# A change to a kernel

A Trainium2 kernel in Tile for eight cores. Each change is traced through the code before it is run; then its result is given, and at the end why.

## The inputs

From the reference program:

~~~python
D_MODEL = 1024
BATCH = 1
SEQ = 256
DEPTH = 2
HEAD_DIM = 64
MIX_WIDTH = 768
MEM_HEADS = 4
MEM_WIDTH = MEM_HEADS * HEAD_DIM
N_MEM = 256
A_Q_HEADS = MIX_WIDTH // HEAD_DIM
A_KV_HEADS = 4
A_GROUP = A_Q_HEADS // A_KV_HEADS
WINDOW = 128
BLOCK = 128
B_HEADS = MIX_WIDTH // (2 * HEAD_DIM)
B_VDIM = 2 * HEAD_DIM
Q_BLOCK = 128
D_FF = 3584
N_EXPERTS = 8
TOP_K = 2
MOE_BLOCK = 128
EPS = 1e-6
NEG_INF = -1e30
N_EVEN = (DEPTH + 1) // 2
N_ODD = DEPTH // 2
A_QW = A_Q_HEADS * HEAD_DIM
A_KVW = A_KV_HEADS * HEAD_DIM
A_IN = A_QW + 2 * A_KVW + MEM_WIDTH
B_IN = 3 * MIX_WIDTH + MEM_WIDTH
OUT_IN = MIX_WIDTH + MEM_WIDTH
kernel_name = 'hybrid_swa_diffattn_memory_moe_encoder'
_drawn_inputs = setup_float32
def setup_float32(seed: int = 0) -> dict:
    key = jax.random.key(0)
    ks = jax.random.split(key, 20)
    f32 = jnp.float32
    def w(k, shape, fan_in):
        return jax.random.normal(k, shape, f32) * fan_in ** -0.5
    x = jax.random.normal(ks[0], (BATCH, SEQ, D_MODEL), f32)
    mem = jax.random.normal(ks[1], (BATCH, N_MEM, D_MODEL), f32)
    norm_g = 1.0 + 0.05 * jax.random.normal(ks[2], (DEPTH, 4, D_MODEL), f32)
    mem_norm_g = 1.0 + 0.05 * jax.random.normal(ks[3], (D_MODEL,), f32)
    w_mem_kv = w(ks[4], (D_MODEL, 2 * MEM_WIDTH), D_MODEL)
    a_w_in = w(ks[5], (N_EVEN, D_MODEL, A_IN), D_MODEL)
    a_sink = 0.5 * jax.random.normal(ks[6], (N_EVEN, A_Q_HEADS), f32)
    a_w_out = w(ks[7], (N_EVEN, OUT_IN, D_MODEL), OUT_IN)
    b_w_in = w(ks[8], (N_ODD, D_MODEL, B_IN), D_MODEL)
    b_lambda = 0.1 * jax.random.normal(ks[9], (N_ODD, 4, HEAD_DIM), f32)
    b_subln_g = 1.0 + 0.05 * jax.random.normal(ks[10], (N_ODD, B_VDIM), f32)
    b_w_out = w(ks[11], (N_ODD, OUT_IN, D_MODEL), OUT_IN)
    ffn_w_gate = w(ks[12], (N_EVEN, D_MODEL, D_FF), D_MODEL)
    ffn_w_up = w(ks[13], (N_EVEN, D_MODEL, D_FF), D_MODEL)
    ffn_w_down = w(ks[14], (N_EVEN, D_FF, D_MODEL), D_FF)
    moe_w_router = w(ks[15], (N_ODD, D_MODEL, N_EXPERTS), D_MODEL)
    moe_w_gate = w(ks[16], (N_ODD, N_EXPERTS, D_MODEL, D_FF), D_MODEL)
    moe_w_up = w(ks[17], (N_ODD, N_EXPERTS, D_MODEL, D_FF), D_MODEL)
    moe_w_down = w(ks[18], (N_ODD, N_EXPERTS, D_FF, D_MODEL), D_FF)
    return {'x': x, 'mem': mem, 'norm_g': norm_g, 'mem_norm_g': mem_norm_g, 'w_mem_kv': w_mem_kv,
            'a_w_in': a_w_in, 'a_sink': a_sink, 'a_w_out': a_w_out,
            'b_w_in': b_w_in, 'b_lambda': b_lambda, 'b_subln_g': b_subln_g, 'b_w_out': b_w_out,
            'ffn_w_gate': ffn_w_gate, 'ffn_w_up': ffn_w_up, 'ffn_w_down': ffn_w_down,
            'moe_w_router': moe_w_router, 'moe_w_gate': moe_w_gate, 'moe_w_up': moe_w_up, 'moe_w_down': moe_w_down}
def setup_float32(seed=0):
    import zlib
    import numpy as np
    out = dict(_drawn_inputs(seed))
    spreads = {}
    factors = {}
    for name, (base, spread) in spreads.items():
        noise = np.random.default_rng([zlib.crc32(name.encode()), seed]).standard_normal(out[name].shape)
        drawn = base * np.exp(spread * noise) if base else spread * noise
        out[name] = jnp.asarray(drawn.astype(out[name].dtype))
    for name, factor in factors.items():
        out[name] = (out[name] * factor).astype(out[name].dtype)
    return out
def setup_inputs():
    return {k: jnp.asarray(v).astype(jnp.bfloat16) for k, v in setup_float32(0).items()}
~~~

## The kernel

This version passes the check below. Parts that the changes do not touch are left out, as marked.

~~~python
import math
import numpy as np
from concourse import bass, mybir
from concourse import dve_ops
from concourse.masks import make_identity
F32 = mybir.dt.float32
BF = mybir.dt.bfloat16
HF = mybir.dt.float16
ACT = mybir.ActivationFunctionType
ALU = mybir.AluOpType
AX = mybir.AxisListType
ds = bass.ds
G8 = [list(range(8))]
# ... lines 14 to 46 left out
def kernel(tc, ins, outs):
    nc = tc.nc
    out = outs[0]
    V, S, P, T, SY = nc.vector, nc.scalar, nc.gpsimd, nc.tensor, nc.sync
# ... lines 51 to 56 left out
    ET = mybir.EngineType
    with ExitStack() as es:
        cst = es.enter_context(tc.sbuf_pool(name="cst", bufs=1))
        sb = es.enter_context(tc.sbuf_pool(name="sb", bufs=1))
        wp = es.enter_context(tc.sbuf_pool(name="wp", bufs=NBUF))
        psp = es.enter_context(tc.psum_pool(name="psp", bufs=1))
        es.enter_context(tc.manual_schedule(engines={ET.PE, ET.SP, ET.Activation, ET.DVE, ET.Pool}))
        def ps(tag, shape, dt=F32):
            return psp.tile(shape, dt, name=f"ps_{tag}", tag=f"bank{tag}")
        def t(shape, dt, name, tag=None, pool=None, bufs=None):
            kw = {}
            if tag:
                kw["tag"] = tag
            if bufs:
                kw["bufs"] = bufs
            return (pool or sb).tile(shape, dt, name=name, **kw)
# ... lines 73 to 76 left out
        xt = t([128, 2, 1024], BF, "xt", "A")
        mt = t([128, 2, 1024], BF, "mt", "B")
        gst = t([80, 128], BF, "gst", pool=cst)
        SY.dma_start(out=xt[:, 0, :], in_=x_v[:, 0, :])
        S.dma_start(out=gst[0:64, :], in_=ins["norm_g"][:, :, :].rearrange("l n (c p) -> (l n c) p", p=128))
        SY.dma_start(out=xt[:, 1, :], in_=x_v[:, 1, :])
        S.dma_start(out=gst[64:72, :], in_=ins["mem_norm_g"][:].rearrange("(c p) -> c p", p=128))
        S.dma_start(out=gst[72:73, :], in_=ins["b_subln_g"][:, :])
# ... lines 85 to 89 left out
        wa = t([128, 8, 384], BF, "wa", "W6")
        wv = t([128, 8, 64], BF, "wv")
        SY.dma_start(out=wa[:, :, 0:192], in_=aw[:, :, ds(grp * 192, 192)])
        SY.dma_start(out=wa[:, :, 256:320], in_=aw[:, :, ds(grp * 64 + 768, 64)])
        SY.dma_start(out=wa[:, :, 192:256], in_=aw[:, :, ds(grp * 64 + 1280, 64)])
        ct = t([128, 8], F32, "ct", pool=cst)
        SY.dma_start(out=ct[:], in_=ct_d[ds(pid, 1), :, :].rearrange("o p f -> (o p) f"))
        d0 = t([128, 256], BF, "d0", pool=cst)
        SY.dma_start(out=d0[:], in_=dist0_d[ds(blk, 1), :, :].rearrange("o p f -> (o p) f"))
        sinkb = t([128, 3], BF, "sinkb", pool=cst)
        SY.dma_start(out=sinkb[:], in_=ins["a_sink"][:, ds(grp * 3, 3)].partition_broadcast(128).rearrange("p o f -> p (o f)"))
        SY.dma_start(out=mt[:, 0, :], in_=m_v[:, 0, :])
        SY.dma_start(out=mt[:, 1, :], in_=m_v[:, 1, :])
        SY.dma_start(out=wv[:], in_=aw[:, :, ds(grp * 64 + 1024, 64)])
        mw = ins["w_mem_kv"].rearrange("(c p) f -> p c f", p=128)
        wmk = t([128, 8, 64], BF, "wmk")
        wmv = t([128, 8, 64], BF, "wmv")
        SY.dma_start(out=wmk[:], in_=mw[:, :, ds(grp * 64, 64)])
        SY.dma_start(out=wmv[:], in_=mw[:, :, ds(grp * 64 + 256, 64)])
        wo = t([128, 2, 1024], BF, "wo", "G")
        SY.dma_start(out=wo[:, 0, :], in_=ins["a_w_out"][0, ds(grp * 192, 128), :])
        SY.dma_start(out=wo[0:64, 1, :], in_=ins["a_w_out"][0, ds(grp * 192 + 128, 64), :])
        SY.dma_start(out=wo[64:128, 1, :], in_=ins["a_w_out"][0, ds(grp * 64 + 768, 64), :])
        d1 = t([128, 2, 256], BF, "d1", pool=cst)
        SY.dma_start(out=d1[:], in_=dist1_d[:, :, :])
        lamb = t([128, 4, 64], BF, "lamb", pool=cst)
        SY.dma_start(out=lamb[:], in_=ins["b_lambda"][0].partition_broadcast(128))
        stream = []
        pads = []
        def zero_pads():
            while pads:
                P.memset(pads.pop()[64:128, 3, :], 0.0)
        def piece(dst, src):
            stream.append((dst, src))
        def feed(n, after=None):
            for _ in range(n):
                if not stream:
                    return
                d, s_ = stream.pop(0)
                i = SY.dma_start(out=d, in_=s_)
                if after is not None:
                    dep(i, after)
# ... lines 132 to 141 stand in the diff
            piece(wd[0:64, 3, :], d[384:448, :])
            piece(wd[:, 0:2, :], d[0:256, :].rearrange("(k p) d -> p k d", p=128))
            piece(wd[:, 2, :], d[256:384, :])
            return wt, wd
        fw, fwd = queue_expert(ins["ffn_w_gate"][0], ins["ffn_w_up"][0], ins["ffn_w_down"][0])
        feed(7)
        bw = ins["b_w_in"][0].rearrange("(c p) f -> p c f", p=128)
        ismem = pid // 6
        midx = (pid - 6) * ismem
        wm1 = t([128, 8, 256], BF, "wm1", "H0")
        mcol = nc.snap(midx * 128, min_val=0, max_val=128)
        piece(wm1[:, :, 0:128], mw[:, :, ds(mcol, 128)])
        piece(wm1[:, :, 128:256], mw[:, :, ds(mcol + 256, 128)])
        wb = t([128, 8, 384], BF, "wb", "W6")
        hidx = nc.snap(pid * (1 - ismem) * 128, min_val=0, max_val=640)
        piece(wb[:, :, 0:128], bw[:, :, ds(nc.snap(pid * 128 + ismem * 1536, min_val=0, max_val=2432), 128)])
        piece(wb[:, :, 128:256], bw[:, :, ds(hidx + 768, 128)])
        piece(wb[:, :, 256:384], bw[:, :, ds(hidx + 1536, 128)])
        wbo = t([128, 1024], BF, "wbo")
        piece(wbo[:], ins["b_w_out"][0])
# ... lines 162 to 168 stand in the diff
        P.memset(onesf[:], 1.0)
        epst = t([128, 1], F32, "epst", pool=cst)
        P.memset(epst[:], EPS)
        identh = t([128, 128], HF, "identh", pool=cst)
        P.tensor_copy(identh[:], ident[:])
        wz = t([128, 512], BF, "wz", pool=cst)
        V.memset(wz[:], 0.0)
        onesb = t([128, 128], BF, "onesb", pool=cst)
        V.memset(onesb[:], 1.0 / 1024)
        ones128 = t([128, 128], BF, "ones128", pool=cst)
        V.memset(ones128[:], 1.0 / 128)
        def warm(n, bank, cols=512):
            if n <= 0:
                return
            w = ps(bank, [128, 512])
            for i in range(n):
                T.matmul(w[:, 0:cols], onesb[:], wz[:, 0:cols], start=True, stop=True)
        warm(W0, 7)
        gps = ps(0, [128, 80], BF)
        T.transpose(gps[:, 0:73], gst[0:73, :], ident[0:73, 0:73])
# ... lines 189 to 192 left out
        scr = t([128, 1024], BF, "scr", "H2")
        ss = t([128, 4], F32, "ss", pool=cst)
        rs = t([128, 4], F32, "rs", pool=cst)
        xgT = t([128, 8, 256], HF, "xgT", "C")
        mgT = t([128, 8, 256], HF, "mgT", "D")
        xres = t([128, 8, 2, 16], F32, "xres")
        def stats(src, i, col):
            S.activation(scr[:], src[:, i, :], ACT.Square, accum_out=ss[:, col:col + 1])
        def trans(src, i, dst, gc, bank, res):
            tp = ps(bank, [128, 8, 128], BF)
            for c in range(8):
                T.transpose(tp[:, c, :], src[:, i, c * 128:(c + 1) * 128], ident[:])
            if gc is None:
                V.tensor_copy(dst[:, :, i * 128:(i + 1) * 128], tp[:])
            else:
                V.tensor_tensor(dst[:, :, i * 128:(i + 1) * 128], tp[:], gc.unsqueeze(2).to_broadcast([128, 8, 128]), ALU.mult)
            if res:
                V.tensor_copy(xres[:, :, i, :], tp[:, :, ds(pid * 16, 16)])
        def rstd(dst, src, scale, n=128):
            S.activation(dst, src, ACT.Ln, bias=epst[0:n, 0:1], scale=scale)
            S.activation(dst, dst, ACT.Exp, scale=-0.5)
        rB = t([128, 2, 256], F32, "rB")
        dg = t([128, 2, 128], F32, "dg", "dgx")
        def rbcast(s_, bank):
            rps = ps(bank, [128, 256])
            for i in range(2):
                V.tensor_scalar(dg[:, i, :], ident[:], rs[:, 2 * s_ + i:2 * s_ + i + 1], None, ALU.mult)
                T.matmul(rps[:, i * 128:(i + 1) * 128], onesf[:], dg[:, i, :], start=True, stop=True)
            V.tensor_copy(rB[:, s_, :], rps[:])
# ... lines 222 to 226 left out
        warm(W1, 7)
# ... lines 228 to 236 left out
        bias0 = t([128, 4, 256], F32, "bias0", "F")
# ... lines 238 to 273 left out
        def scores(n, bias, st_, st2, pe_, nm_, sm_, src, init):
            V.custom_op(dve_ops.TENSOR_TENSOR_REDUCE_ADD_MIN, out=st_, in0=src, in1=bias, s0=init, s1=-1.0, accum_out=nm_)
            S.activation(pe_, st2, ACT.Exp, scale=-1.0, bias=nm_, accum_out=sm_)
# ... lines 277 to 287 left out
        mkT = t([128, 256], HF, "mkT", "mm")
        V.tensor_tensor(mkT[64:128, :], mkps[64:128, :], rB[64:128, 1, :], ALU.mult)
# ... lines 290 to 296 left out
        for i in range(2):
            S.activation(vt[:, i, :], vps[:, i, :], ACT.Copy, scale=rs[:, i:i + 1])
        def norm_t(hp):
            V.reciprocal(rd[:, 2 * hp:2 * hp + 2], sm[:, 2 * hp:2 * hp + 2])
            for h in (2 * hp, 2 * hp + 1):
                V.tensor_scalar(dgr[:, h, :], identh[:], rd[:, h:h + 1], None, ALU.mult)
# ... lines 303 to 308 left out
        S.copy(pT[:, 0:2], ptp[:])
# ... lines 310 to 314 left out
        for i in range(2):
            S.activation(mvt[:, i, :], mvps[:, i, :], ACT.Copy, scale=rs[:, 2 + i:3 + i])
        ptp = norm_t(1)
        S.copy(pT[:, 2], ptp[:, 0])
# ... lines 319 to 326 left out
        V.tensor_copy(mixT[:], ops0[:])
        osend = t([128, 8, 8, 16], HF, "osend", "K1")
        for half in range(2):
            op = ps(6 + half, [128, 4, 128])
            for cc in range(4):
                c = half * 4 + cc
                for k in range(2):
# ... lines 334 to 351 stand in the diff
        for i in range(2):
            V.tensor_tensor(lscr[:, i, :], lamb[:, 2 * i, :], lamb[:, 2 * i + 1, :], ALU.mult)
            V.reduce_sum(lsum[:, i:i + 1], lscr[:, i, :], axis=AX.X)
        S.activation(lsum[:], lsum[:], ACT.Exp)
        lam_init = 0.8 - 0.6 * math.exp(-0.3)
        nlam = t([128, 1], F32, "nlam", pool=cst)
        V.tensor_tensor(nlam[:], lsum[:, 1:2], lsum[:, 0:1], ALU.subtract)
        V.tensor_scalar(nlam[:], nlam[:], lam_init, ct[:, 4:5], ALU.subtract, ALU.mult)
        hf = t([128, 1], F32, "hf", pool=cst)
        V.tensor_scalar(hf[:], ct[:, 4:5], -0.5, None, ALU.mult)
        gsub = t([128, 1], F32, "gsub", pool=cst)
        V.tensor_scalar(gsub[:], gT[:, 72:73], 1.0 - lam_init, ct[:, 4:5], ALU.mult, ALU.mult)
        V.tensor_tensor(gsub[:], gsub[:], ct[:, 5:6], ALU.add)
        def rms_stat(src_cbt, nm):
            sq = t([128, 8, 2, 16], BF, f"sq{nm}", "sq", bufs=2)
            S.activation(sq[:], src_cbt, ACT.Square)
            warm(WS, 7)
            mp = ps(1, [128, 32])
            for c in range(8):
                T.matmul(mp[:], onesb[:], sq[:, c, :, :].rearrange("p b t -> p (b t)"), start=(c == 0), stop=(c == 7))
            r = t([128, 32], F32, f"r{nm}", "rr", bufs=2)
# ... lines 373 to 376 left out
        def post_norm(o_cbt, l, n, xin, nm, dt=F32):
            u = t([128, 8, 2, 16], F32, f"u{nm}", "u", bufs=2)
            V.tensor_tensor(u[:], o_cbt, gbc(l, n), ALU.mult)
            r = rms_stat(o_cbt, nm)
            warm(WP, 7)
            V.tensor_tensor(u[:], u[:], r, ALU.mult)
            xo = t([128, 8, 2, 16], dt, f"x{nm}", "xo" if dt == F32 else "h4b", bufs=3 if dt == F32 else 1)
            V.tensor_tensor(xo[:], u[:], xin[:], ALU.add)
            return xo
        def pre_norm(xin, l, n, nm, dt=HF):
            r = rms_stat(xin[:], nm)
            warm(WQ, 7)
            u = t([128, 8, 2, 16], F32, f"u{nm}", "u", bufs=2)
# ... lines 390 to 407 stand in the diff
        hid = t([128, 4, 256], HF, "hid", "K1")
        V.memset(hid[64:128, 3, :], 0.0)
        sg = t([128, 4, 256], F32, "sg", "A")
        big = t([128, 8, 8, 32], HF, "fsend", "B")
        fb = [ps(2 + i, [128, 2, 256]) for i in range(4)]
# ... lines 413 to 447 stand in the diff
        kmp = ps(4, [128, 256])
        for c in range(8):
            T.matmul(kmp[:], wm1s[:, c, 0:128], mgT[:, c, :], start=(c == 0), stop=(c == 7))
        V.scalar_tensor_tensor(km[:], kmp[:], ct[:, 5:6], rB[:, 1, :], ALU.mult, ALU.mult)
        vmp = ps(5, [128, 2, 128])
        for i in range(2):
            for c in range(8):
                T.matmul(vmp[:, i, :], mgT[:, c, i * 128:(i + 1) * 128], wm1s[:, c, 128:256], start=(c == 0), stop=(c == 7))
        for i in range(2):
            for a in range(2):
                V.tensor_scalar(vm[:, a, i, a * 64:a * 64 + 64], vmp[:, i, a * 64:a * 64 + 64], rs[:, 2 + i:3 + i], ct[:, 5:6], ALU.mult, ALU.mult)
        bias1 = t([128, 2, 256], F32, "bias1", pool=cst)
        P.tensor_scalar(bias1[:], d1[:], ct[:, 3:4], None, ALU.mult)
# ... lines 461 to 491 stand in the diff
                T.matmul(s1[a][:, qb, :], q1[a * 64:a * 64 + 64, qb * 128:(qb + 1) * 128], k1[a * 64:a * 64 + 64, :], start=True, stop=True)
        v1s = t([128, 256], HF, "v1s", "mm")
        S.copy(v1s[:], v1t[:])
        v1p = ps(7, [128, 2, 128], HF)
        for i in range(2):
            T.transpose(v1p[:, i, :], v1s[:, i * 128:(i + 1) * 128], identh[:])
        vab = t([128, 2, 2, 128], HF, "vab")
        st1 = t([128, 2, 2, 256], F32, "st1", "A")
# ... lines 500 to 502 left out
        pe1 = t([128, 2, 2, 256], HF, "pe1", "H1")
# ... lines 504 to 508 left out
        V.scalar_tensor_tensor(vab[:, 0], v1p[:], ct[:, 4:5], vm[:, 0], ALU.mult, ALU.add)
# ... lines 510 to 512 left out
        def norm1(qb):
            for a in range(2):
                i = qb * 2 + a
                V.reciprocal(rd1[:, i:i + 1], sm1[:, i:i + 1])
                V.tensor_scalar(dgr1[:, i, :], identh[:], rd1[:, i:i + 1], None, ALU.mult)
# ... lines 518 to 520 left out
        V.scalar_tensor_tensor(vab[:, 1], v1p[:], nlam[:, 0:1], vm[:, 1], ALU.mult, ALU.add)
        S.copy(pT1[:, 0], tps[0][:])
        norm1(1)
        V.tensor_copy(pT1[:, 1, 0], tps[1][:, 0])
        S.copy(pT1[:, 1, 1], tps[1][:, 1])
# ... lines 526 to 529 left out
        sq1 = t([128, 256], BF, "sq1")
        S.activation(sq1[:], o1p[:].rearrange("p a b -> p (a b)"), ACT.Square)
        ms1 = ps(1, [128, 256])
        T.matmul(ms1[:], ones128[:], sq1[:], start=True, stop=True)
        og1 = t([128, 256], F32, "og1", "km")
        V.tensor_scalar(og1[:], o1p[:].rearrange("p a b -> p (a b)"), gsub[:, 0:1], None, ALU.mult)
        r1 = t([128, 256], F32, "r1", "dgx")
        S.activation(r1[:], ms1[:], ACT.Ln, bias=epst[:, 0:1])
        S.activation(r1[:], r1[:], ACT.Exp, scale=hf[:, 0:1])
# ... lines 539 to 547 stand in the diff
        P.iota(io8[:], pattern=[[1, 8]], base=0, channel_multiplier=0, allow_small_or_imprecise_dtypes=True)
        io = t([128, 256], BF, "io", pool=cst)
        P.iota(io[:], pattern=[[1, 256]], base=0, channel_multiplier=0, allow_small_or_imprecise_dtypes=True)
        tri = t([128, 2, 128], BF, "tri", pool=cst)
        P.memset(tri[:], 1.0)
# ... lines 553 to 559 stand in the diff
        u4 = t([128, 8, 2, 16], F32, "u6", "u", bufs=2)
        V.tensor_tensor(u4[:], x3[:], gbc(1, 2), ALU.mult)
        mp = ps(1, [128, 32])
        for c in range(8):
            T.matmul(mp[:], onesb[:], sq[:, c, :, :].rearrange("p b t -> p (b t)"), start=(c == 0), stop=(c == 7))
        mpt = ps(4, [32, 1])
        for c in range(8):
            T.matmul(mpt[:], sq[:, c, :, :].rearrange("p b t -> p (b t)"), onesb[:, 0:1], start=(c == 0), stop=(c == 7))
# ... lines 568 to 570 left out
        r4 = t([128, 32], F32, "r6", "rr", bufs=2)
# ... lines 572 to 583 left out
        V.tensor_scalar(ma[:], io8[:], if8[:, 0:1], None, ALU.is_equal)
        h4b = t([128, 8, 2, 16], HF, "h4b")
        V.tensor_tensor(h4b[:], u4[:], r4[:].rearrange("p (b t) -> p b t", b=2).unsqueeze(1).to_broadcast([128, 8, 2, 16]), ALU.mult)
        row = t([32, 1032], HF, "row", "K1")
        tp = ps(3, [32, 8, 128], HF)
        for c in range(8):
            T.transpose(tp[:, c, :], h4b[:, c, :, :].rearrange("p b t -> p (b t)"), identh[:])
        V.scalar_tensor_tensor(ma[:], io8[:], if8[:, 1:2], ma[:], ALU.is_equal, ALU.add)
        nm = t([32, 1], F32, "nm")
        V.tensor_scalar(nm[:], m8[:, 0:1], rt[:, 0:1], -1.0, ALU.mult, ALU.mult)
        ex = t([32, 8], F32, "ex")
        S.activation(ex[:], lgs[:], ACT.Exp, bias=nm[:, 0:1], scale=rt[:, 0:1])
        S.copy(row[:, 0:512], tp[:, 0:4].rearrange("p c d -> p (c d)"))
        gsum = t([32, 1], F32, "gsum")
        V.tensor_tensor(ex[:], ex[:], ma[:], ALU.mult)
# ... lines 599 to 673 stand in the diff
                for j in range(7):
                    o = pa[:, j, :] if j < 3 else pb[:, j - 3, :]
                    for c in range(8):
# ... lines 677 to 684 stand in the diff
                V.tensor_tensor(hid[64:128, 0:3, :], pb[0:64, 1:4, :], sg[64:128, 0:3, :], ALU.mult)
                hids[e] = hid
            yss = {}
            def down(e, wd):
                ys = t([128, 2, 512], HF, "ys", "ys", bufs=2)
                for hf in range(2):
# ... lines 691 to 697 stand in the diff
                    for i in range(4):
                        yp[i] = ps(i, [128, 2, 8, 32])
                for c in range(8):
                    T.matmul(yp[c // 2][:, c % 2], yss[e][:, c // 4, (c % 4) * 128:(c % 4 + 1) * 128], cT[:, e].rearrange("p b t -> p (b t)"),
                             start=(e == 0 and c % 2 == 0), stop=(e == 7 and c % 2 == 1))
# ... lines 703 to 739 stand in the diff
            comb(7)
            for i in range(4):
                for b in range(2):
                    dst = ysend[:, :, 2 * i:2 * i + 2, b * 16:(b + 1) * 16].rearrange("p s c t -> p c s t")
                    src = yp[i][:].rearrange("p c x y -> p c (x y)")[:, :, b * 128:(b + 1) * 128].rearrange("p c (s t) -> p c s t", s=8)
                    if first:
                        (V.tensor_copy if i % 2 == 0 else S.copy)(dst, src)
                    else:
                        V.tensor_tensor(dst, src, dst, ALU.add)
        moe_pass(0, True)
# ... lines 750 to 758 stand in the diff
        for c in range(8):
            T.transpose(tp[:, c, :], xb[:, c, :, :].rearrange("p b t -> p (b t)"), ident[:])
        orow = t([32, 1024], BF, "orow", "K1")
        V.tensor_copy(orow[:, 0:512], tp[:, 0:4].rearrange("p c d -> p (c d)"))
# ... lines 763 to 770 stand in the diff
~~~

## The check

Each version is built for the chip and then run in the instruction-level simulator with its race detector on. The run must end, and the outputs must be finite and agree with the reference within bounds. A version can fail by a data race, a semaphore race, a deadlock, NaN or inf, wrong values, a read of memory that it has not written, or a refusal by the build. The simulator fills memory that was never written with NaN and refuses most reads of bytes that still belong to an earlier tile. Tile gives a tile its slot at its first write; tiles of one tag take their slots in the order in which the code first writes them, while other ready work may be reordered; a deadlock over slots is found when the kernel is built. The race detector takes semaphore waits and drains, with what follows from them, as order. Queue order serves between TensorE's matmuls and transposes, except in the row-tile case below; on another engine it does not order a compute instruction's write after an earlier compute instruction's read, whatever the distance. It also counts as data races, when nothing orders them, two engines on one PSUM bank and 32-partition quadrant, reads included; two matmuls from different row tiles of one tiling mode into one bank and quadrant; and two Pool instructions in which different Q7 cores both read or both write the same 16 partitions, the cores being counted from each operand's start partition. A wait on an engine's compute instruction covers its earlier compute instructions. Most reads of SBUF or PSUM bytes last written under another tensor's name are refused, padding included.

## Change 1, to the kernel above

~~~diff
--- before.py
+++ after.py
@@ -132,10 +132,13 @@
                     after = None
         def gu_view(w):
             return w.rearrange("(c p) f -> p c f", p=128)
-        def queue_expert(g, u, d):
+        def queue_expert(g, u, d, fill=False):
             wt = wp.tile([128, 8, 896], BF, name="wgu", tag="gu")
             wd = wp.tile([128, 4, 1024], BF, name="wdn", tag="wd")
-            pads.append(wd)
+            if fill:
+                piece(wd[64:128, 3, :], d[384:448, :])
+            else:
+                pads.append(wd)
             for o, w in ((0, g), (448, u)):
                 for hf in range(2):
                     piece(wt[:, 4 * hf:4 * hf + 4, o:o + 448], gu_view(w)[:, 4 * hf:4 * hf + 4, :])
@@ -162,7 +165,7 @@
         wr = t([128, 8, 8], BF, "wr", pool=cst)
         piece(wr[:], ins["moe_w_router"][0].rearrange("(c p) e -> p c e", p=128))
         gw, uw, dw = ins["moe_w_gate"][0], ins["moe_w_up"][0], ins["moe_w_down"][0]
-        experts = [queue_expert(gw[e], uw[e], dw[e]) for e in range(NPRE)]
+        experts = [queue_expert(gw[e], uw[e], dw[e]) for e in range(NPRE - 1)]
         ident = t([128, 128], BF, "ident", pool=cst)
         make_identity(nc, ident[:])
         onesf = t([128, 128], F32, "onesf", pool=cst)
@@ -334,18 +337,22 @@
                     T.matmul(op[:, cc, :], wo[:, k, c * 128:(c + 1) * 128], mixT[:, k, :], start=(k == 0), stop=(k == 1))
             dst = osend[:, :, half * 4:half * 4 + 4, :].rearrange("p s c t -> p c s t")
             src = op[:].rearrange("p c (s t) -> p c s t", s=8)
-            (V.tensor_copy if half == 0 else S.copy)(dst, src)
-        orecv = t([128, 8, 128], HF, "orecv", "H1")
+            fl = (V.tensor_copy if half == 0 else S.copy)(dst, src)
+        orecv = t([128, 8, 8, 16], HF, "orecv", "H1")
+        def exchange(pairs, **pat):
+            with tc.collective(replica_groups=G8, shared_outs=[d for d, _ in pairs], sems=len(pairs)) as cc:
+                ns = [cc.remote_dma_broadcast_einops(d, s_, remote_sem=cc.sems[i], **pat) for i, (d, s_) in enumerate(pairs)]
+                for i, (d, _) in enumerate(pairs):
+                    cc.wait_inc(cc.sems[i], ns[i], acquire=[d])
         def a2a(dst, src):
-            with tc.collective(replica_groups=G8, shared_outs=[dst], sems=1) as cc:
-                n = cc.remote_dma_broadcast_einops(dst, src, remote_sem=cc.sems[0], rearrange="R p S f -> S p R f")
-                return cc.wait_inc(cc.sems[0], n, acquire=[dst])
-        def allgather(dst, src, pat="R p f -> S p R f"):
-            with tc.collective(replica_groups=G8, shared_outs=[dst], sems=1) as cc:
-                n = cc.remote_dma_broadcast_einops(dst, src, remote_sem=cc.sems[0], repeat=pat)
-                return cc.wait_inc(cc.sems[0], n, acquire=[dst])
-        a2a(orecv[:], osend[:].rearrange("p s c t -> p s (c t)"))
+            exchange([(dst[:, :, 4 * h:4 * h + 4, :].rearrange("p r c n -> p r (c n)"), src[:, :, 4 * h:4 * h + 4, :].rearrange("p r c n -> p r (c n)"))
+                      for h in range(2)], rearrange="R p S f -> S p R f")
+        def allgather(dst, src):
+            exchange([(dst[:, :, 4 * h:4 * h + 4, :].rearrange("p r c n -> p r (c n)"), src[:, 4 * h:4 * h + 4].rearrange("p c b t -> p (c b t)"))
+                      for h in range(2)], repeat="R p f -> S p R f")
+        a2a(orecv, osend)
         feed(NF1)
+        feed(NF2, fl)
         warm(4, 7)
         lscr = t([128, 2, 64], F32, "lscr", pool=cst)
         lsum = t([128, 2], F32, "lsum", pool=cst)
@@ -390,18 +397,19 @@
             V.tensor_tensor(u[:], xin[:], gbc(l, n), ALU.mult)
             h = t([128, 8, 2, 16], dt, f"h{nm}", "h", bufs=2)
             return h, V.tensor_tensor(h[:], u[:], r, ALU.mult), u, r
-        o1 = ps(0, [128, 2, 8, 16])
-        for g in range(4):
-            last = T.matmul(o1[:].rearrange("p b c t -> p (b c t)"), identh[:],
-                            orecv[:, 2 * g:2 * g + 2, :].rearrange("p b f -> p (b f)"), start=(g == 0), stop=(g == 3))
-        feed(NF2, last)
-        x1 = post_norm(o1[:].rearrange("p b c t -> p c b t"), 0, 1, xres, "1")
+        o1 = ps(0, [128, 8, 2, 16])
+        for h in range(2):
+            for g in range(4):
+                last = T.matmul(o1[:, 4 * h:4 * h + 4].rearrange("p c b t -> p b c t"), identh[:],
+                                orecv[:, 2 * g:2 * g + 2, 4 * h:4 * h + 4, :], start=(g == 0), stop=(g == 3))
+        x1 = post_norm(o1[:], 0, 1, xres, "1")
         h1, hi, _, _ = pre_norm(x1, 0, 2, "2")
         S.preload_act_table_set("silu_and_others")
         wm1s = t([128, 8, 256], HF, "wm1s", "H3")
         V.tensor_tensor(wm1s[:], wm1[:], gmem.unsqueeze(2).to_broadcast([128, 8, 256]), ALU.mult)
         hT = t([128, 8, 8, 32], HF, "hT", "C")
-        allgather(hT[:].rearrange("p r c n -> p r (c n)"), h1[:].rearrange("p c b t -> p (c b t)"))
+        allgather(hT, h1)
+        feed(NF3, hi)
         warm(WX, 7)
         def sw_mul(hid, sg, pa, k):
             pass
@@ -413,35 +421,50 @@
         def blkp(j):
             return fb[j // 2][:, j % 2, :]
         first = None
-        for j in [3, 0, 4, 1, 5, 2, 6]:
-            for c in range(8):
-                mm = T.matmul(blkp(j), fw[:, c, j * 128:(j + 1) * 128], hT[:, :, c, :], start=(c == 0), stop=(c == 7))
+        for h in range(2):
+            for j in (3, 0, 4, 6):
+                for c in range(4 * h, 4 * h + 4):
+                    mm = T.matmul(blkp(j), fw[:, c, j * 128:(j + 1) * 128], hT[:, :, c, :], start=(c == 0), stop=(c == 7))
                 if first is None:
                     first = mm
-                    feed(NF3, first)
+        for j in (3, 0, 4, 1, 5, 2):
+            if j in (1, 5, 2):
+                for c in range(8):
+                    T.matmul(blkp(j), fw[:, c, j * 128:(j + 1) * 128], hT[:, :, c, :], start=(c == 0), stop=(c == 7))
             if j < 4:
                 n = 64 if j == 3 else 128
                 S.activation(sg[0:n, j, :], blkp(j)[0:n], ACT.Silu)
+                if j == 3:
+                    V.tensor_tensor(hid[0:64, 3, :], blkp(6)[64:128], sg[0:64, 3, :], ALU.mult)
+                if j == 2:
+                    V.tensor_tensor(hid[0:64, 2, :], blkp(5)[64:128], sg[0:64, 2, :], ALU.mult)
+                    V.tensor_tensor(hid[64:128, 2, :], blkp(6)[0:64], sg[64:128, 2, :], ALU.mult)
             else:
                 k = j - 4
                 V.tensor_tensor(hid[0:64, k, :], blkp(3 + k)[64:128], sg[0:64, k, :], ALU.mult)
                 V.tensor_tensor(hid[64:128, k, :], blkp(4 + k)[0:64], sg[64:128, k, :], ALU.mult)
-                if k == 2:
-                    V.tensor_tensor(hid[0:64, 3, :], blkp(6)[64:128], sg[0:64, 3, :], ALU.mult)
         S.preload_act_table_set("natural_log_exp_and_others")
-        def down_out(get_lhs, rhs_of_k, K, send, banks):
+        def down_out(get_lhs, rhs_of_k, ks, send, banks):
+            pts = [ps(b, [128, 2, 256]) for b in banks]
+            def mms(cp, kl):
+                for ci in range(2):
+                    for k in kl:
+                        T.matmul(pts[cp][:, ci, :], get_lhs(k, cp * 2 + ci), rhs_of_k(k), start=(ci == 0 and k == ks[0]), stop=(ci == 1 and k == ks[-1]))
+            early = ks[:-1]
+            for cp in range(2):
+                mms(cp, early)
             for cp in range(4):
-                pt = ps(banks[cp], [128, 2, 256])
-                for ci in range(2):
-                    c = cp * 2 + ci
-                    for k in range(K):
-                        T.matmul(pt[:, ci, :], get_lhs(k, c), rhs_of_k(k), start=(k == 0), stop=(k == K - 1))
+                mms(cp, ks[-1:] if cp < 2 else ks)
                 dst = send[:, :, cp * 2:cp * 2 + 2, :].rearrange("p s c n -> p c s n")
-                src = pt[:].rearrange("p c (s n) -> p c s n", s=8)
-                (V.tensor_copy if cp % 2 == 0 else S.copy)(dst, src)
-        down_out(lambda k, c: fwd[:, k, c * 128:(c + 1) * 128], lambda k: hid[:, k, :], 4, big, (6, 0, 2, 3))
-        frecv = t([128, 8, 256], HF, "frecv", "D")
-        a2a(frecv[:], big[:].rearrange("p s c n -> p s (c n)"))
+                src = pts[cp][:].rearrange("p c (s n) -> p c s n", s=8)
+                last = (V.tensor_copy if cp % 2 == 0 else S.copy)(dst, src)
+            return last
+        fl = down_out(lambda k, c: fwd[:, k, c * 128:(c + 1) * 128], lambda k: hid[:, k, :], [3, 0, 1, 2], big, (6, 0, 2, 3))
+        frecv = t([128, 8, 8, 32], HF, "frecv", "F")
+        a2a(frecv, big)
+        experts.append(queue_expert(gw[NPRE - 1], uw[NPRE - 1], dw[NPRE - 1]))
+        zero_pads()
+        feed(NF4, fl)
         km = t([128, 256], F32, "km", "km")
         vm = t([128, 2, 2, 128], F32, "vm", "H2")
         P.memset(vm[:], 0.0)
@@ -461,31 +484,29 @@
         warm(WX, 7)
         def sum8(recv, tag):
             o = ps(tag, [128, 8, 2, 16])
-            for r in range(8):
-                last = T.matmul(o[:].rearrange("p c b t -> p (c b t)"), identh[:], recv[:, r, :], start=(r == 0), stop=(r == 7))
+            for h in range(2):
+                for r in range(8):
+                    last = T.matmul(o[:, 4 * h:4 * h + 4].rearrange("p c b t -> p (c b t)"), identh[:],
+                                    recv[:, r, 4 * h:4 * h + 4, :].rearrange("p c n -> p (c n)"), start=(r == 0), stop=(r == 7))
             return o, last
         f1, last = sum8(frecv, 0)
-        feed(NF4, last)
         x2 = post_norm(f1[:], 0, 3, x1, "3")
         h2, hi, _, _ = pre_norm(x2, 1, 0, "4")
         hT1 = t([128, 8, 8, 32], HF, "hT1", "E")
-        allgather(hT1[:].rearrange("p r c n -> p r (c n)"), h2[:].rearrange("p c b t -> p (c b t)"))
+        allgather(hT1, h2)
+        feed(NF5, hi)
         warm(WX, 7)
         q1p = ps(4, [128, 256])
-        for c in range(8):
-            mm = T.matmul(q1p[:], wb[:, c, 0:128], hT1[:, :, c, :], start=(c == 0), stop=(c == 7))
-            if c == 0:
-                feed(NF5, mm)
+        k1p = ps(5, [128, 256])
+        v1t = ps(6, [128, 256])
+        for h in range(2):
+            for i, o in enumerate((q1p, k1p, v1t)):
+                for c in range(4 * h, 4 * h + 4):
+                    mm = T.matmul(o[:], wb[:, c, i * 128:(i + 1) * 128], hT1[:, :, c, :], start=(c == 0), stop=(c == 7))
         q1 = t([128, 256], HF, "q1", "qq")
         S.activation(q1[:], q1p[:], ACT.Copy, scale=0.125)
-        k1p = ps(5, [128, 256])
-        for c in range(8):
-            T.matmul(k1p[:], wb[:, c, 128:256], hT1[:, :, c, :], start=(c == 0), stop=(c == 7))
         k1 = t([128, 256], HF, "k1", "kk")
         V.scalar_tensor_tensor(k1[:], k1p[:], ct[:, 4:5], km[:], ALU.mult, ALU.add)
-        v1t = ps(6, [128, 256])
-        for c in range(8):
-            T.matmul(v1t[:], wb[:, c, 256:384], hT1[:, :, c, :], start=(c == 0), stop=(c == 7))
         s1 = [ps(2 + a, [128, 2, 256]) for a in range(2)]
         for qb in range(2):
             for a in range(2):
@@ -539,9 +560,10 @@
         mix1 = t([128, 256], HF, "mix1", "mx")
         V.tensor_tensor(mix1[:], og1[:], r1[:], ALU.mult)
         bsend = t([128, 8, 8, 32], HF, "bsend", "B")
-        down_out(lambda k, c: wbo[:, c * 128:(c + 1) * 128], lambda k: mix1[:], 1, bsend, (2, 3, 5, 6))
-        brecv = t([128, 8, 256], HF, "brecv", "D")
-        a2a(brecv[:], bsend[:].rearrange("p s c n -> p s (c n)"))
+        fl = down_out(lambda k, c: wbo[:, c * 128:(c + 1) * 128], lambda k: mix1[:], [0], bsend, (2, 3, 5, 6))
+        brecv = t([128, 8, 8, 32], HF, "brecv", "D")
+        a2a(brecv, bsend)
+        feed(NF6, fl)
         wrf = t([128, 8, 8], F32, "wrf", pool=cst)
         V.tensor_copy(wrf[:], wr[:])
         io8 = t([32, 8], F32, "io8", pool=cst)
@@ -553,7 +575,6 @@
         P.affine_select(out=tri[:, 0, :], in_=tri[:, 0, :], compare_op=ALU.is_gt, fill=0.0, base=0, pattern=[[1, 128]], channel_multiplier=-1)
         warm(WX, 7)
         o2, last = sum8(brecv, 0)
-        feed(NF6, last)
         x3 = post_norm(o2[:], 1, 1, x2, "5")
         sq = t([128, 8, 2, 16], BF, "sq6", "sq", bufs=2)
         S.activation(sq[:], x3[:], ACT.Square)
@@ -599,75 +620,72 @@
         V.reduce_sum(gsum[:], ex[:], axis=AX.X)
         V.reciprocal(gsum[:], gsum[:])
         V.tensor_scalar(row[:, 1024:1032], ex[:], gsum[:, 0:1], None, ALU.mult)
-        S.copy(row[:, 512:1024], tp[:, 4:8].rearrange("p c d -> p (c d)"))
+        rowi = S.copy(row[:, 512:1024], tp[:, 4:8].rearrange("p c d -> p (c d)"))
         S.preload_act_table_set("silu_and_others")
         hall = t([128, 2, 1032], HF, "hall", "F")
         def gather_rows(dst, src):
-            with tc.collective(replica_groups=G8, shared_outs=[dst[:]], sems=1) as cc:
-                n = 0
-                for b in range(2):
-                    n += cc.remote_dma_broadcast_einops(dst[:, b, :], src[b * 16:(b + 1) * 16, :], remote_sem=cc.sems[0], repeat="R t f -> S (R t) f")
-                return cc.wait_inc(cc.sems[0], n, acquire=[dst[:]])
+            exchange([(dst[:, b, :], src[b * 16:(b + 1) * 16, :]) for b in range(2)], repeat="R t f -> S (R t) f")
         gather_rows(hall, row)
-        warm(WX, 7)
+        feed(200, rowi)
+        warm(WH, 7)
         pa, pb = ps(5, [128, 3, 128]), ps(6, [128, 4, 128])
-        V.memset(pa[:], 0.0)
-        V.memset(pb[:], 0.0)
+        T.matmul(pa[:].rearrange("p a b -> p (a b)"), onesb[:], wz[:, 0:384], start=True, stop=True)
+        T.matmul(pb[:].rearrange("p a b -> p (a b)"), onesb[:], wz[:], start=True, stop=True)
+        def zero_gt():
+            gt_ = [ps(i, [128, 4, 128]) for i in range(4)]
+            for g in gt_:
+                T.matmul(g[:].rearrange("p a b -> p (a b)"), onesb[:], wz[:], start=True, stop=True)
+            return gt_
+        gt0 = zero_gt()
         M = t([128, 2, 8], F32, "M")
         V.tensor_scalar(M[:], hall[:, :, 1024:1032], 0.0, None, ALU.is_gt)
         Mb = t([128, 2, 8], BF, "Mb")
         V.tensor_copy(Mb[:], M[:])
         rk = ps(4, [128, 3, 8])
         mm = T.matmul(rk[:, 0, :], tri[:, 0, :], Mb[:, 0, :], start=True, stop=True)
-        feed(200, mm)
         T.matmul(rk[:, 1, :], tri[:, 0, :], Mb[:, 1, :], start=True, stop=False)
         T.matmul(rk[:, 1, :], tri[:, 1, :], Mb[:, 0, :], start=False, stop=True)
         T.matmul(rk[:, 2, :], tri[:, 1, :], Mb[:, 0, :], start=True, stop=False)
         T.matmul(rk[:, 2, :], tri[:, 1, :], Mb[:, 1, :], start=False, stop=True)
-        G = t([128, 2, 8], F32, "Gf")
-        V.tensor_copy(G[:], hall[:, :, 1024:1032])
+        cnti = t([1, 8], mybir.dt.int32, "cnti")
+        V.tensor_scalar(cnti[:], rk[0:1, 2, :], 128.0, 1.0, ALU.min, ALU.max)
         rks = t([128, 3, 8], F32, "rks")
         V.tensor_copy(rks[:], rk[:])
         ysend = t([128, 8, 8, 32], HF, "ysend", "B")
+        hidm = [t([128, 4, 128], HF, f"hidm{i}") for i in range(2)]
+        for i in range(2):
+            P.memset(hidm[i][64:128, 3, :], 0.0)
         mxi = t([1, 1], mybir.dt.int32, "mxi")
         over = []
-        cnti = t([1, 2, 8], mybir.dt.int32, "cnti")
-        def counts():
-            cnt = t([1, 8], F32, "cnt")
-            for i, off in ((0, 0), (1, 128)):
-                P.tensor_scalar(cnt[:], rks[0:1, 2, :], float(-off), 128.0, ALU.add, ALU.min)
-                P.tensor_scalar(cnti[:, i, :], cnt[:], 1.0, None, ALU.max)
+        cntf = t([1, 8], F32, "cntf")
         def overflow():
-            mxc = t([1, 1], F32, "mxc")
-            V.reduce_max(mxc[:], rks[0:1, 2, :], axis=AX.X)
-            V.tensor_copy(mxi[:], mxc[:])
             over.append(nc.values_load(mxi[0:1, 0:1], min_val=0, max_val=256))
         def moe_pass(off, first):
-            pm = t([128, 2, 8, 128], HF, "pm", "C")
-            pg = t([128, 2, 8, 128], HF, "pg", "A")
+            pm = t([128, 2, 8, 128], BF, "pm", "C")
+            gs = t([128, 8], F32, "gs", "gs")
             xes = [t([128, 2, 8, 128], BF, f"xe{i}", f"H{i}") for i in range(4)]
-            cT = t([128, 8, 2, 128], HF, "cT", "E")
+            cT = t([128, 8, 2, 128], BF, "cT", "E")
             yp = [None] * 4
-            def onehots(pr):
-                for e in (2 * pr, 2 * pr + 1):
-                    for b in range(2):
-                        V.tensor_scalar(pm[:, b, e, :], io[:, off:off + 128], rks[:, b, e:e + 1], M[:, b, e:e + 1], ALU.is_equal, ALU.mult)
-                    for b in range(2):
-                        P.tensor_scalar(pg[:, b, e, :], io[:, off:off + 128], rks[:, b, e:e + 1], G[:, b, e:e + 1], ALU.is_equal, ALU.mult)
-            def gather(pr):
-                for cp in range(4):
-                    pt = ps(cp, [128, 2, 2, 128])
-                    for ci in range(2):
+            def onehots(e):
+                for b in range(2):
+                    (V if e < 2 else P).tensor_scalar(pm[:, b, e, :], io[:, off:off + 128], rks[:, b, e:e + 1], M[:, b, e:e + 1], ALU.is_equal, ALU.mult)
+            def gather(e):
+                for hf in range(2):
+                    pt = gt[(e % 2) * 2 + hf]
+                    for ci in range(4):
                         for b in range(2):
-                            T.matmul(pt[:, ci], hall[:, b, (cp * 2 + ci) * 128:(cp * 2 + ci + 1) * 128], pm[:, b, 2 * pr:2 * pr + 2, :],
-                                     start=(b == 0), stop=(b == 1))
-                    (V.tensor_copy if cp % 2 == 0 else S.copy)(xes[pr][:, :, cp * 2:cp * 2 + 2, :].rearrange("p e c s -> p c e s"), pt[:])
-            def ctrans(h):
-                tpc = ps(7 if h else 4, [128, 4, 2, 128], HF)
-                for i in range(4):
-                    for b in range(2):
-                        T.transpose(tpc[:, i, b, :], pg[:, b, h * 4 + i, :], identh[:])
-                S.copy(cT[:, h * 4:h * 4 + 4], tpc[:])
+                            c = hf * 4 + ci
+                            T.matmul(pt[:, ci, :].shape_from_register(srs[e]), hall[:, b, c * 128:(c + 1) * 128],
+                                     pm[:, b, e, :].shape_from_register(srs[e]), start=(b == 0), stop=(b == 1))
+                    (V.tensor_copy if hf == 0 else S.copy)(xes[e // 2][:, e % 2, hf * 4:hf * 4 + 4, :], pt[:])
+            def ctrans(e):
+                pc = ps(7 if e % 2 else 4, [128, 257])
+                for b in range(2):
+                    T.matmul(pc[:, b * 128:(b + 1) * 128], pm[:, b, e, :], ident[:], start=(b == 0), stop=False)
+                for b in range(2):
+                    T.matmul(pc[:, 256:257], pm[:, b, e, :], hall[:, b, 1024 + e:1025 + e], start=False, stop=(b == 1))
+                V.tensor_copy(gs[:, e:e + 1], pc[:, 256:257])
+                S.copy(cT[:, e].rearrange("p b t -> p (b t)"), pc[:, 0:256])
             hids = {}
             def gu(e, wt):
                 xe = xes[e // 2]
@@ -677,8 +695,7 @@
                         T.matmul(o.shape_from_register(srs[e]), wt[:, c, j * 128:(j + 1) * 128],
                                  xe[:, e % 2, c, :].shape_from_register(srs[e]), start=(c == 0), stop=(c == 7))
                 sg = t([128, 4, 128], F32, "sgm", "sgm", bufs=2)
-                hid = t([128, 4, 128], HF, "hidm", "hidm", bufs=2)
-                P.memset(hid[64:128, 3, :], 0.0)
+                hid = hidm[e % 2]
                 S.activation(sg[:, 0:3, :], pa[:], ACT.Silu)
                 S.activation(sg[0:64, 3, :], pb[0:64, 0, :], ACT.Silu)
                 V.tensor_tensor(hid[0:64, :, :], pb[64:128, :, :], sg[0:64, :, :], ALU.mult)
@@ -691,7 +708,10 @@
                     yd = ps(7 if hf else 4, [128, 512])
                     for k in range(4):
                         T.matmul(yd[:], hids[e][:, k, :], wd[:, k, hf * 512:(hf + 1) * 512], start=(k == 0), stop=(k == 3))
-                    (V.tensor_copy if hf == 0 else S.copy)(ys[:, hf, :], yd[:])
+                    if hf == 0:
+                        V.tensor_scalar(ys[:, hf, :], yd[:], gs[:, e:e + 1], None, ALU.mult)
+                    else:
+                        S.activation(ys[:, hf, :], yd[:], ACT.Copy, scale=gs[:, e:e + 1])
                 yss[e] = ys
             def comb(e):
                 if e == 0:
@@ -703,37 +723,50 @@
             W = dict(enumerate(experts)) if first else {}
             def need(e):
                 if e < 8 and e not in W:
-                    W[e] = queue_expert(gw[e], uw[e], dw[e])
-                    zero_pads()
+                    W[e] = queue_expert(gw[e], uw[e], dw[e], True)
                     feed(200)
-            if first:
-                counts()
-            onehots(0)
-            gather(0)
+            def ahead(e):
+                if first and e + NPRE < 8:
+                    W[e + NPRE] = queue_expert(gw[e + NPRE], uw[e + NPRE], dw[e + NPRE], True)
+                    feed(200)
+            if not first:
+                P.tensor_scalar(cntf[:], rks[0:1, 2, :], -128.0, 128.0, ALU.add, ALU.min)
+                P.tensor_scalar(cnti[:], cntf[:], 1.0, None, ALU.max)
+            gt = gt0 if first else zero_gt()
             _, cv = nc.values_load_multi_w_load_instructions(
-                cnti[0:1, 1 if off else 0, :], engines=[ET.PE], min_val=1, max_val=128,
+                cnti[0:1, :], engines=[ET.PE], min_val=1, max_val=128,
                 skip_runtime_bounds_check_because="the counts are clamped to 1..128 on DVE")
             srs = [T.shape_register(e) for e in range(8)]
+            for h in range(2):
+                T.move_shape(srs[4 * h:4 * h + 4], [[(1, cv[4 * h + i])] for i in range(4)])
             for e in range(8):
-                T.move_shape([srs[e]], [[(1, cv[e])]])
-            onehots(1)
-            need(0)
-            gu(0, W[0][0])
-            onehots(2)
-            gather(1)
-            onehots(3)
-            gather(2)
-            gather(3)
-            ctrans(0)
-            ctrans(1)
-            for e in range(1, 8):
+                onehots(e)
+            for p in range(4):
+                gather(2 * p)
+                gather(2 * p + 1)
+                if p >= 2:
+                    down(p - 2, W[p - 2][1])
+                if p < 2:
+                    ctrans(2 * p)
+                    ctrans(2 * p + 1)
+                need(p)
+                gu(p, W[p][0])
+                ahead(p)
+                if p >= 2:
+                    ctrans(2 * p)
+                    ctrans(2 * p + 1)
+            comb(0)
+            comb(1)
+            down(2, W[2][1])
+            if first:
+                V.tensor_reduce(mxi[:], rks[0:1, 2, :], axis=AX.X, op=ALU.max)
+            for e in range(4, 8):
                 need(e)
                 gu(e, W[e][0])
-                if e >= 2:
-                    comb(e - 2)
+                ahead(e)
+                comb(e - 2)
                 down(e - 1, W[e - 1][1])
-                need(e + NPRE - 1)
-                if e == 5 and first and FALLBACK:
+                if e == 4 and first and FALLBACK:
                     overflow()
             comb(6)
             down(7, W[7][1])
@@ -750,9 +783,10 @@
         if FALLBACK:
             with tc.If(over[0] > 128):
                 moe_pass(128, False)
+                warm(ALIGN, 4)
         S.preload_act_table_set("natural_log_exp_and_others")
-        yrecv = t([128, 8, 256], HF, "yrecv", "D")
-        a2a(yrecv[:], ysend[:].rearrange("p s c n -> p s (c n)"))
+        yrecv = t([128, 8, 8, 32], HF, "yrecv", "D")
+        a2a(yrecv, ysend)
         m1, _ = sum8(yrecv, 0)
         xb = post_norm(m1[:], 1, 3, x3, "7", BF)
         tp = ps(2, [32, 8, 128], BF)
@@ -763,8 +797,10 @@
         S.copy(orow[:, 512:1024], tp[:, 4:8].rearrange("p c d -> p (c d)"))
         ga = t([128, 2, 1024], BF, "ga", "G")
         gather_rows(ga, orow)
-        SY.dma_start(out=out[0].rearrange("(b p) d -> p b d", p=128), in_=ga[:])
-NBUF, NPRE = 5, 4
-W0, W1, WX, WS, WP, WQ, WR = 0, 0, 8, 2, 7, 4, 2
-NF1, NF2, NF3, NF4, NF5, NF6 = 3, 4, 8, 2, 7, 3
+        for b in range(2):
+            SY.dma_start(out=out[0, b * 128:(b + 1) * 128, :], in_=ga[:, b, :])
+NBUF, NPRE = 5, 5
+W0, W1, WX, WS, WP, WQ, WH = 0, 0, 8, 2, 7, 4, 4
+NF1, NF2, NF3, NF4, NF5, NF6 = 1, 6, 9, 7, 10, 9
 FALLBACK = True
+ALIGN = 40
~~~

### Trace

1. Hunks in order.
 - `queue_expert(..., fill)`: writes `wd[64:128, 3]` by DMA instead of by a Pool memset (tag `wd`, 5 slots).
 - `experts`: `NPRE - 1` = 4 at first; the fifth is appended after the FFN.
 - `exchange`: two shared outputs and two semaphores; `orecv`, `frecv`, `brecv`, `yrecv` become [128,8,8,n]; `frecv` moves to tag F.
 - `o1`: becomes c-b-t in bank 0.
 - FFN: interleaved groups in banks 2 to 5. `down_out`: k order [3,0,1,2], banks 6,0,2,3.
 - `sum8` in halves; `q1p`, `k1p`, `v1t` interleaved in banks 4,5,6.
 - Router tail: zeroing by matmul, `gt0` in banks 0 to 3, `cnti` [1,8], `hidm` fixed pair.
 - `moe_pass`: `pm` BF, `gs`, gather with register shapes, `ctrans` by matmul, new order, `ahead`.
 - Tail: `warm(ALIGN, 4)` in the If, output in two DMAs, new feed constants.

2. Stream counts. After `feed(7)` the queue holds wm1 2, wb 3, wbo 1, wr 1, and 4×7 = 28 expert pieces: 35. NF1+NF2 = 7 covers every piece up to `wr`, so `wm1` is written before `wm1s` reads it. NF3 = 9 leaves 19; the append gives 26; NF4+NF5+NF6 = 7+10+9 = 26. Nothing remains, and `feed(200, rowi)` returns at once. All five experts are queued before the MoE.

3. Weight slots. fw and e0..e3 fill five; e4 comes after `down_out` has read `fwd`. Its Pool memset waits for those matmuls, which need nothing later from Pool, and the `a2a` is ahead of it. `ahead(0)` writes e5's `wd` before the code reaches `down(0)`. Does that deadlock? SP waits for a free `wd` slot; PE continues through gu(0), gu(1), down(0), whose operands are e0..e1 data already queued. e5's `wt` pieces precede its `wd` on SP. e6 and e7 queue behind and are needed only at gu(6), gu(7). Even if the freed slot had to be e3's, `down(3)` precedes gu(5). `overflow()` at e = 4 follows down(3), so SP can reach its load. No cycle.

4. Pads. For fill tiles rows 64:128 of k = 3 are finite weights, multiplied by `hidm[64:128, 3]` = 0. Each `hidm` memset precedes the passes, and the two V multiplies write only `[0:64, :, :]` and `[64:128, 0:3, :]`. The e4 pad is written by `zero_pads()`. NaN from a pad is excluded.

5. Exchanges. For h = 0, slice c 0..3 of `osend` is (4·16) = 64 contiguous elements per r, likewise in `orecv`; h = 1 takes c 4..7. The union is all eight. Each half has its own semaphore, waited with its own count and `acquire=[d]`, so increments of one half cannot satisfy the other. `allgather` gives 4·2·16 = 128 = 4·32. `gather_rows` keeps the pattern, one block per semaphore. The internals of `tc.collective` are not printed.

6. `o1`. The output view p-b-c-t of c 4h..4h+3 matches `orecv[:, 2g:2g+2, 4h:4h+4, :]`: 2·4·16. The start at h = 1, g = 0 clears the bank's written bits, but group h = 0 has ended and its data stays, as the Trainium skill's PSUM page states for `first_mm`. `sum8` behaves alike.

7. FFN banks. j = 3,0,4,6 lie in banks 3,2,4,5: one open group per bank across both halves. Groups 1,5,2 then start in banks 2,4,3 after their mates ended. Multiplies: k=3 uses block 6 upper; k=0 blocks 3 upper and 4 lower, after Silu 0; k=1 blocks 4 upper and 5 lower, after Silu 1; k=2 blocks 5 upper and 6 lower, after Silu 2. All of `hid` is written and mapped to up columns as before.

8. `down_out`. cp = 0: ci 0, k 3 starts; ci 1, k 3 has start false on cleared bits, so it overwrites; k 0,1 add; later k 2 adds for both. cp = 1 the same in bank 0. cp 2,3 run whole. For `[0]`, early is empty, ci 0 starts and ci 1 overwrites. Correct.

9. `frecv` in F: 8·8·32·2 = 4096 B, as `bias0`; `hall` is 4128 B later, after `sum8` has read. `mgT` stays in D for `kmp` and `vmp`. The three projections have separate banks 4,5,6.

10. Zeroing. `wz` is zero, so the matmuls write 384 and 512 columns of 0. `gt0` banks 0 to 3 wait for `o2`, `mp`, score and `tp` readers. Gather writes only the first count columns, then reads the full `pt`: columns beyond are zero or stale finite values in a written bank. They end in slots where one-hot columns are zero, so `gs` and `cT` are 0.

11. `ctrans`. 257 fp32 = 1028 B, one bank. b = 0 clears the bits; columns 128:256 overwrite; column 256 overwrites for b = 0 and adds for b = 1. `pm` [token, slot] transposed against `ident` gives `cT[slot, token]`; the column gives the gate per slot. Scaling `ys` by `gs` equals the former weighted `cT`. BF with HF operands already meet in `wb` × `hT1`. V and S both read `pc`; Tile serialises two engines on a bank of one tensor.

12. Reuse. Banks 0 to 3: all gathers end at p = 3, before `comb(0)`. `hidm[0]`: gu(0), down(0), gu(2), down(2), gu(4). `hidm[1]`: gu(1), down(1), gu(3), down(3), gu(5). `ys`: down(0), down(1), comb(0), comb(1), down(2), then comb(2), down(3). Last: comb(5), down(6), comb(6), down(7), comb(7). No order is inverted.

13. Counts. `cnti` reads `rk[0:1, 2, :]` from PSUM on V, fp32 to int32, clamped to 1..128; legal. `srs` and `gt` are bound before the first gather. `tensor_reduce` with max into int32 `mxi` is a 4-byte output with no accumulation; whether the builder's check looks at it is not shown. The grouped `move_shape` gives four registers four lists, the old form lengthened.

14. Fallback. `cntf` and `cnti` on Pool both start at partition 0, so the same core handles both; Tile orders the read. `need` loads each expert before `gu`, and five slots suffice. `warm(40, 4)` writes a bank no one reads afterwards. The mean load is 64 tokens per expert, so the branch is probably skipped anyway.

15. Weighing. No fault was met on the printed lines. The riskiest new access is e5's `wd` write queued ahead of `down(0)`; it closes because `down(p - 2, W[p - 2][1])` on PE needs nothing behind it on SP. Remaining doubt lies in unprinted rules for sliced shared outputs, grouped `move_shape` and the int32 reduce. The forecast is a pass.

Verdict before the run: it passes the check (chance of passing: 80 in 100).

### Result

The version passed the check.

## Why change 1 passed

A near version deadlocked:

~~~text
concourse.bass_interp.DeadlockException: Deadlock detected!
Tile wdn_312 (needed by I-412, InstMemset from kernel.py::121) is waiting for a slot of tag 'wd' of pool 'wp' (bufs=5); all of that tag's slots are held by wdn_151, wdn_314, wdn_316, wdn_318, wdn_320.
If the tiles on a line above must be live at the same time, raise bufs= for their tag or give some of them another tag.
Core 0, ins I-413, InstMemset from kernel.py::121 deadlocked waiting for instruction I-412, InstMemset from kernel.py::121 to start in instruction I-413
[cut]
~~~

From that version to this one (the hunks that bear on the fault; 9 others are left out):

~~~diff
--- before.py
+++ after.py
@@ -133,8 +133,11 @@
         def gu_view(w):
             return w.rearrange("(c p) f -> p c f", p=128)
-        def queue_expert(g, u, d):
+        def queue_expert(g, u, d, fill=False):
             wt = wp.tile([128, 8, 896], BF, name="wgu", tag="gu")
             wd = wp.tile([128, 4, 1024], BF, name="wdn", tag="wd")
-            pads.append(wd)
+            if fill:
+                piece(wd[64:128, 3, :], d[384:448, :])
+            else:
+                pads.append(wd)
             for o, w in ((0, g), (448, u)):
                 for hf in range(2):
@@ -163,5 +166,5 @@
         piece(wr[:], ins["moe_w_router"][0].rearrange("(c p) e -> p c e", p=128))
         gw, uw, dw = ins["moe_w_gate"][0], ins["moe_w_up"][0], ins["moe_w_down"][0]
-        experts = [queue_expert(gw[e], uw[e], dw[e]) for e in range(NPRE)]
+        experts = [queue_expert(gw[e], uw[e], dw[e]) for e in range(NPRE - 1)]
         ident = t([128, 128], BF, "ident", pool=cst)
         make_identity(nc, ident[:])
@@ -460,4 +463,6 @@
         frecv = t([128, 8, 8, 32], HF, "frecv", "F")
         a2a(frecv, big)
+        experts.append(queue_expert(gw[NPRE - 1], uw[NPRE - 1], dw[NPRE - 1]))
+        zero_pads()
         feed(NF4, fl)
         km = t([128, 256], F32, "km", "km")
~~~

The version holds because the slots of tag `wd` suffice at each point where a pad is zeroed. `NBUF, NPRE = 5, 5` gives five. With `range(NPRE - 1)`, the FFN's `wd` and four experts' fill exactly those five. The fifth expert is appended only after `down_out` has issued the reads of `fwd`. Its Pool memset then waits for matmuls that need nothing behind it on Pool.

The near version built all five experts at the start, so six `wd` tiles stood in `pads`. `pads.pop()` takes the last first. The FFN tile `wdn_151` already held a slot from `feed(7)`, and the memsets of `wdn_320`, `wdn_318`, `wdn_316` and `wdn_314` took the other four. I-412, for `wdn_312`, then needed a sixth. The message shows I-413 stuck behind it; by the pop order that is very likely the memset of `wdn_151`. The FFN down matmuls need that pad, and only they let `wdn_151` go: a cycle. The first call of `zero_pads()` is in left-out lines.

The deciding rule, from the message and the code: a tile takes its slot at its first write, and under `tc.manual_schedule` with Pool among its engines a Pool instruction waiting for a slot blocks those behind it. In the later loads `fill=True` removes Pool memsets altogether; their `wd` wait stands on SP, while PE reaches `down(0)` on loaded data.

On a chip. No chip run of this version is shown, and a pass in the simulator leaves that open.

The trace in hindsight. The forecast was right. Step 3 decided it: "fw and e0..e3 fill five; e4 comes after `down_out` has read `fwd`" is the property the near version lacks.

One statement in it is false: "e5's `wt` pieces precede its `wd` on SP". With `fill=True` the first piece is `wd[64:128, 3, :]`, so SP waits for a `wd` slot before any e5 `wt` piece. The conclusion stands, since gu(0), gu(1) and down(0) use loaded experts.

The counts 35, 19 and 26 recompute correctly.

The pass settles for the checker the doubts on sliced shared outputs, the grouped `move_shape` and the int32 reduce. Steps 5 and 10 rested partly on unprinted lines. Step 14's fallback branch is not shown to have run.

To carry over. When prefetch depth grows to the pool's `bufs`, count every tile first written before the oldest one is released, and follow the order of those first writes on their queue, here the reversed order of `pads.pop()`. Under `tc.manual_schedule`, a write waiting for a slot must not stand ahead of a write that the slot's holder still needs.
